# A change to a kernel

A Trainium2 kernel in Tile for eight cores. Each change is traced through the code before it is run; then its result is given, and at the end why.

## The inputs

From the reference program:

~~~python
D_MODEL = 1024
BATCH = 1
SEQ = 512
DEPTH = 1
CTX_LEN = 256
GRID_W = 64
HG_HEADS = 8
HG_DK = 128
HG_DV = 128
HG_WK = HG_HEADS * HG_DK
HG_WV = HG_HEADS * HG_DV
HG_CHUNK = 32
RT_HEADS = 8
RT_DK = D_MODEL // RT_HEADS
RT_DV = 2 * D_MODEL // RT_HEADS
RT_WK = RT_HEADS * RT_DK
RT_WV = RT_HEADS * RT_DV
RT_CHUNK = 64
ROPE_BASE = 10000.0
D_FF = ((8 * D_MODEL // 3 + 255) // 256) * 256
EPS = 1e-6
GN_EPS = 1e-5
_SPLIT_SIZES = (HG_WK, HG_WK, HG_WK, HG_WV, HG_WV, RT_WK, RT_WK, RT_WV, RT_WV, D_MODEL, D_MODEL)
D_IN = sum(_SPLIT_SIZES)
_SPLIT_POINTS = tuple(int(v) for v in np.cumsum(_SPLIT_SIZES)[:-1])
kernel_name = "hybrid_hgrn2_retention_dit_block"
_drawn_inputs = setup_float32
def setup_float32(seed: int = 0) -> dict:
    key = jax.random.key(0)
    ks = jax.random.split(key, 24)
    f32 = jnp.float32
    def nrm(k, shape, scale):
        return jax.random.normal(k, shape, f32) * scale
    gamma = 1.0 - 2.0 ** (-5.0 - jnp.arange(RT_HEADS, dtype=f32))
    theta0 = jnp.log(gamma) - jnp.log1p(-gamma)
    return {
        "x": nrm(ks[0], (BATCH, SEQ, D_MODEL), 1.0),
        "c": nrm(ks[1], (BATCH, D_MODEL), 1.0),
        "ctx": nrm(ks[2], (BATCH, CTX_LEN, D_MODEL), 1.0),
        "c_ctx": nrm(ks[3], (D_MODEL,), 1.0),
        "w_mod": nrm(ks[4], (DEPTH, D_MODEL, 6 * D_MODEL), 0.5 * D_MODEL ** -0.5),
        "b_mod": nrm(ks[5], (DEPTH, 6 * D_MODEL), 0.02),
        "norm1_w": 1.0 + nrm(ks[6], (DEPTH, D_MODEL), 0.02),
        "norm2_w": 1.0 + nrm(ks[7], (DEPTH, D_MODEL), 0.02),
        "w_in": nrm(ks[8], (DEPTH, D_MODEL, D_IN), D_MODEL ** -0.5),
        "hg_lb_fwd": nrm(ks[9], (DEPTH + 1, HG_WK), 0.1),
        "hg_lb_bwd": nrm(ks[10], (DEPTH + 1, HG_WK), 0.1),
        "hg_norm_w": 1.0 + nrm(ks[11], (DEPTH, HG_WV), 0.02),
        "rt_theta_fwd": theta0 + nrm(ks[12], (DEPTH, RT_HEADS), 0.1),
        "rt_theta_bwd": theta0 + nrm(ks[13], (DEPTH, RT_HEADS), 0.1),
        "w_proj_hgrn": nrm(ks[14], (DEPTH, HG_WV, D_MODEL), HG_WV ** -0.5),
        "w_proj_ret": nrm(ks[15], (DEPTH, RT_WV, D_MODEL), RT_WV ** -0.5),
        "w_out": nrm(ks[16], (DEPTH, D_MODEL, D_MODEL), D_MODEL ** -0.5),
        "w_ffn_gate": nrm(ks[17], (DEPTH, D_MODEL, D_FF), D_MODEL ** -0.5),
        "w_ffn_up": nrm(ks[18], (DEPTH, D_MODEL, D_FF), D_MODEL ** -0.5),
        "w_ffn_down": nrm(ks[19], (DEPTH, D_FF, D_MODEL), D_FF ** -0.5),
        "final_norm_w": 1.0 + nrm(ks[20], (D_MODEL,), 0.02),
    }
def setup_float32(seed=0):
    import zlib
    import numpy as np
    out = dict(_drawn_inputs(seed))
    spreads = {}
    factors = {'norm1_w': 8.0,
     'norm2_w': 8.0,
     'hg_lb_fwd': 8.0,
     'hg_lb_bwd': 8.0,
     'hg_norm_w': 8.0,
     'final_norm_w': 2.949}
    for name, (base, spread) in spreads.items():
        noise = np.random.default_rng([zlib.crc32(name.encode()), seed]).standard_normal(out[name].shape)
        drawn = base * np.exp(spread * noise) if base else spread * noise
        out[name] = __import__('jax').numpy.asarray(drawn.astype(out[name].dtype))
    for name, factor in factors.items():
        out[name] = (out[name] * factor).astype(out[name].dtype)
    return out
def setup_inputs():
    return {k: jnp.asarray(v).astype(jnp.bfloat16) for k, v in setup_float32(0).items()}
~~~

## The kernel

This version passes the check below. Parts that the changes do not touch are left out, as marked.

~~~python
import numpy as np
import ml_dtypes
import concourse.bass as bass
from concourse import mybir
from concourse.libnrt import PhysicalAddress, get_dma_mask_from_physical, logical_to_physical_core_id
BF = mybir.dt.bfloat16
F32 = mybir.dt.float32
U8 = mybir.dt.uint8
ACT = mybir.ActivationFunctionType
ALU = mybir.AluOpType
GROUPS = [list(range(8))]
D = 1024
L = 512
LC = 256
DFF = 2816
EPS = 1e-6
GN_EPS = 1e-5
CH = ("core_a", "core_b", "hbm")
def input_shard_spec():
    return {
        "x": (None, CH, None),
        "ctx": (None, CH, None),
        "c": (None, CH),
        "c_ctx": (CH,),
        "w_mod": (None, CH, None),
        "hg_lb_fwd": (None, CH),
        "hg_lb_bwd": (None, CH),
        "hg_norm_w": (None, CH),
        "rt_theta_fwd": (None, CH),
# ... lines 30 to 33 left out
def _consts():
# ... lines 35 to 46 left out
    for fn in (np.cos, np.sin):
        v = fn(ang).T
        row = np.concatenate([v[0:32, 0::64], np.ones((32, 8), np.float32)])
        cl = np.concatenate([np.ones((32, 64), np.float32), v[32:64, 0:64]])
        tab = np.concatenate([row, cl], axis=1)
        tabs.append(np.concatenate([tab, tab]))
    rope = np.concatenate(tabs + [rot], axis=1).astype(bf)
    return rope
def _to_root(arm):
    def phys(r):
        return logical_to_physical_core_id(arm.logical - arm.logical % 8 + r, arm.node_id_4, trn_type="TRN2")
    root = phys(0)
    masks = [get_dma_mask_from_physical(phys(r), root) for r in range(8)]
    rank = arm.logical % 8
    return rank, masks[rank], PhysicalAddress.from_phys(root, node_id=arm.node_id_4), sum(bin(m).count("1") for m in masks[1:])
def kernel(tc, ins, outs):
    nc = tc.nc
# ... lines 64 to 66 left out
    pid = nc.sync.partition_id()
    dma = nc.sync.dma_start
    V, S, P, T = nc.vector, nc.scalar, nc.gpsimd, nc.tensor
    w_in, w_mod, b_mod = ins["w_in"], ins["w_mod"], ins["b_mod"]
    def after(a, b):
        tc.add_manual_dep(
            a.ins, b.ins.name,
            mybir.DependencyInfo(mybir.DependencyClass.Sync, mybir.DependencyReason.DATA), reason="order",
        )
    cp = tc.sbuf_pool(name="const", bufs=1)
    wp = tc.sbuf_pool(name="weights", bufs=1)
    psA = tc.psum_pool(name="psA", bufs=1)
    with cp as cp, wp as wp, psA as ps:
        def mm(name="mm"):
            return ps.tile([128, 512], F32, name=name, tag="mm", bufs=3)
        def scp(name="sc"):
            return ps.tile([128, 512], F32, name=name, tag="sc", bufs=2)
        s1 = tc.sbuf_pool(name="stage1", bufs=1)
        s1p = s1.__enter__()
        win = s1p.tile([128, 8, 1664], BF, name="win")
        hT = s1p.tile([128, 8, 768], BF, name="hT")
        rope = s1p.tile([128, 2, 512], BF, name="rope")
        wm2 = s1p.tile([128, 4096], BF, name="wm2")
        dst = s1p.tile([128, 896], F32, name="dst")
        dc1 = s1p.tile([128, 640], F32, name="dc1")
        wpa = wp.tile([128, 8, D], BF, name="wpa")
        wpb = wp.tile([128, 16, D], BF, name="wpb")
        wo = wp.tile([128, 8, D], BF, name="wo")
        wg = wp.tile([128, 8, 352], BF, name="wg")
        wu = wp.tile([128, 8, 352], BF, name="wu")
        sA = tc.sbuf_pool(name="stageA", bufs=1)
        sAp = sA.__enter__()
        order_a = tc.manual_schedule(
            engines={
                mybir.EngineType.SP, mybir.EngineType.Activation, mybir.EngineType.DVE, mybir.EngineType.Pool,
                mybir.EngineType.PE,
            }
        )
        order_a.__enter__()
        xr = cp.tile([96, D], BF, name="xr")
        ct = cp.tile([128, 2], BF, name="ct")
        ident = cp.tile([128, 128], BF, name="ident")
        wm1 = sAp.tile([128, 2048], BF, name="wm1")
        rows = cp.tile([60, 128], BF, name="rows")
        fnr = cp.tile([17, 128], BF, name="fnr")
        thr = cp.tile([1, 2], BF, name="thr")
        sdma, pdma = nc.scalar.dma_start, nc.gpsimd.dma_start
        onesf = cp.tile([128, 256], F32, name="onesf")
        epsc = cp.tile([128, 2], F32, name="epsc")
        ones = cp.tile([128, 128], BF, name="ones")
        zer = sAp.tile([128, 512], BF, name="zer")
        P.memset(epsc[:, 0:1], EPS)
        P.memset(epsc[:, 1:2], GN_EPS)
        iou = sAp.tile([128, 128], mybir.dt.int32, name="iou")
        ios = sAp.tile([128, 128], mybir.dt.int32, name="ios")
        P.iota(iou[:], [[1, 128]], base=0, channel_multiplier=0)
        P.iota(ios[:], [[0, 128]], base=0, channel_multiplier=1)
        pdma(out=thr[:, 0:1], in_=ins["rt_theta_fwd"][:, :])
        pdma(out=thr[:, 1:2], in_=ins["rt_theta_bwd"][:, :])
        pdma(out=rows[56:58, :], in_=ins["hg_lb_fwd"][:, :])
        pdma(out=rows[58:60, :], in_=ins["hg_lb_bwd"][:, :])
        sdma(out=ct[:, 0:1], in_=ins["c"][0, :].rearrange("(p o) -> p o", o=1))
        sdma(out=ct[:, 1:2], in_=ins["c_ctx"][:].rearrange("(p o) -> p o", o=1))
        S.preload_act_table_set("natural_log_exp_and_others")
        npm = sAp.tile([128, 2, 128], F32, name="npm")
        n0 = sAp.tile([128, 896], F32, name="n0")
        dc2 = sAp.tile([128, 640], F32, name="dc2")
        ev1 = sAp.tile([128, 9, 32], F32, name="ev1")
        KP = ((0, 2), (2, 5), (5, 8))
        xall = [sAp.tile([128, 8, b - a, 64], BF, name=f"xall{a}") for a, b in KP]
        call = cp.tile([128, 8, 8, 32], BF, name="call")
        cc1 = tc.collective(
            replica_groups=GROUPS, shared_outs=[ev1[:, 0:8, :]] + [t[:] for t in xall] + [call[:]], sems=5
        )
        cc = cc1.__enter__()
        dma(out=xr[0:64, :], in_=ins["x"][0, :, :])
        dma(out=xr[64:96, :], in_=ins["ctx"][0, :, :])
        dma(out=rows[0:48, :], in_=b_mod[0, :].rearrange("(r c) -> r c", c=128))
        dma(out=wm1[:], in_=w_mod[0, :, 0:2048])
        dma(out=rows[48:56, :], in_=ins["norm1_w"][0, :].rearrange("(r c) -> r c", c=128))
        ctm = cp.tile([128, 2], F32, name="ctm")
        P.tensor_scalar(ctm[:], ct[:], -80.0, None, ALU.max)
        P.iota(n0[:], [[1, 896]], base=-384, channel_multiplier=-1, allow_small_or_imprecise_dtypes=True)
        P.tensor_scalar(npm[:, 0, :], n0[:, 384:512], 0.0, None, ALU.max)
        P.tensor_scalar(npm[:, 1, :], n0[:, 384:512], 0.0, None, ALU.min)
        V.memset(zer[:], 0.0)
        V.memset(ones[:], 1.0)
        V.memset(onesf[:], 1.0)
        wrm = ps.tile([128, 512], F32, name="wrm", tag="o", bufs=3)
        for q in range(9):
            T.matmul(wrm[:], zer[:, 0:128], zer[:], start=True, stop=True)
        offs = dict(hq=0, hff=1024, hfb=2048, hi=3072, hg=4096, rq=5120, rk=6144, rv=7168, rg=9216, gab=11264)
        order = ["hff", "hfb", "hq", "hi", "rv", "rk", "rq", "hg", "rg", "gab"]
        col = {}
# ... lines 161 to 164 left out
        def load_win(n, k0=0, k1=8):
            w = 256 if n in ("rv", "rg", "gab") else 128
            return dma(
                out=win[:, k0:k1, col[n] : col[n] + w],
                in_=w_in[0, 128 * k0 : 128 * k1, bass.ds(pid * w + offs[n], w)].rearrange("(k p) c -> p k c", p=128),
            )
        load_win("hff", 0, 6)
        load_win("hfb", 0, 2)
        scc = cp.tile([128, 2], BF, name="scc")
        dmy = cp.tile([128, 1], F32, name="dmy")
        ssq = cp.tile([96, 1], F32, name="ssq")
        rst = cp.tile([96, 1], F32, name="rst")
        xn = sAp.tile([96, D], BF, name="xn")
        sg1 = cp.tile([128, 2], F32, name="sg1")
        ssb = cp.tile([96, 1], F32, name="ssb")
        sqt = sAp.tile([96, 320], BF, name="sqt")
        V.tensor_tensor(iou[:], iou[:], ios[:], ALU.bitwise_xor)
        V.tensor_scalar(ident[:], iou[:], 0.0, None, ALU.is_equal)
        V.scalar_tensor_tensor(
            xn[:, 0:704], xr[:, 0:704], 1.0, xr[:, 0:704], ALU.mult, ALU.mult, accum_out=ssq[:]
        )
        S.activation(sqt[:], xr[:, 704:1024], ACT.Square, accum_out=ssb[:])
        S.activation(ssb[:], ssb[:], ACT.Identity, scale=1.0 / D, bias=epsc[0:96, 0:1])
        S.activation(sg1[:], ctm[:], ACT.Exp, scale=-1.0)
        S.activation(rst[:], ssq[:], ACT.Ln, scale=1.0 / D, bias=ssb[:, 0:1])
        S.activation(rst[:], rst[:], ACT.Exp, scale=-0.5)
        S.activation(sg1[:], sg1[:], ACT.Ln, bias=onesf[:, 0:1])
        S.activation(sg1[:], sg1[:], ACT.Exp, scale=-1.0)
        for h in range(2):
            V.tensor_scalar(xn[:, 512 * h : 512 * h + 512], xr[:, 512 * h : 512 * h + 512], rst[:, 0:1], None, ALU.mult)
        P.tensor_tensor(scc[:], ct[:], sg1[:], ALU.mult)
        xsx = sAp.tile([128, 8, 64], BF, name="xsx")
        xsc = sAp.tile([128, 8, 32], BF, name="xsc")
        ms = cp.tile([128, 32], F32, name="ms")
        m1 = scp("m1")
        tps = []
        for hf in range(4):
            tp = ps.tile([128, 2, 96], BF, name="tp", tag="mm" if hf < 3 else "o", bufs=3)
            tps.append(tp)
            for k in range(2):
                kq = 2 * hf + k
                T.transpose(tp[:, k, :], xn[:, 128 * kq : 128 * kq + 128], ident[0:96, 0:96])
        for q in range(16):
            T.matmul(m1[:, 2 * q : 2 * q + 2], wm1[:, 128 * q : 128 * q + 128], scc[:], start=True, stop=True)
        V.tensor_copy(xsx[:, 0:2, :], tps[0][:, :, 0:64])
        V.tensor_copy(xsx[:, 2:4, :], tps[1][:, :, 0:64])
        V.tensor_copy(xsx[:, 4:6, :], tps[2][:, :, 0:64])
        V.tensor_copy(xsx[:, 6:8, :], tps[3][:, :, 0:64])
        msi = V.tensor_copy(ms[:], m1[:, 0:32])
        thp = scp("thp")
        cols = cp.tile([128, 60], F32, name="cols")
        T.matmul(thp[:, 0:2], ones[0:1, :], thr[:], start=True, stop=True)
        rpt = ps.tile([128, 60], BF, name="rpt", tag="sc", bufs=2)
        T.transpose(rpt[:], rows[:], ident[0:60, 0:60])
        V.tensor_copy(cols[:], rpt[:])
        bsl = ev1[:, 8, :].rearrange("p (s k v) -> p s k v", s=2, v=2)
        V.tensor_copy(bsl[:, 0], cols[:, 0:8].unsqueeze(2).to_broadcast([128, 8, 2]))
        V.tensor_scalar(bsl[:, 1], cols[:, 8:16].unsqueeze(2).to_broadcast([128, 8, 2]), 1.0, None, ALU.add)
        xoT = cp.tile([128, 8, 64], F32, name="xoT")
        tpo = ps.tile([128, 8, 64], BF, name="tpo", tag="o", bufs=3)
        for k in range(8):
            T.transpose(tpo[:, k, :], xr[0:64, 128 * k : 128 * k + 128], ident[0:64, 0:64])
        ho = cp.tile([128, 2], F32, name="ho")
        lg = cp.tile([128, 2], F32, name="lg")
        lab = cp.tile([128, 2], F32, name="lab")
        S.activation(lab[:], thp[:, 0:2], ACT.Abs)
        S.activation(lab[:], lab[:], ACT.Exp, scale=-1.0)
        S.activation(lab[:], lab[:], ACT.Ln, bias=onesf[:, 0:1])
        V.tensor_scalar(lg[:], thp[:, 0:2], 0.0, None, ALU.min)
        S.preload_act_table_set("exp_and_others")
        V.tensor_tensor(lg[:], lg[:], lab[:], ALU.subtract)
        bias2 = cp.tile([128, 2], F32, name="bias2")
        V.tensor_scalar(bias2[:, 0:1], lg[:, 0:1], 512.0, None, ALU.mult)
        V.tensor_scalar(bias2[:, 1:2], lg[:, 1:2], 256.0, None, ALU.mult)
        nlgb = cp.tile([128, 1], F32, name="nlgb")
        V.tensor_scalar(nlgb[:], lg[:, 1:2], -1.0, None, ALU.mult)
        for hf in range(4):
            V.tensor_copy(xsc[:, 2 * hf : 2 * hf + 2, :], tps[hf][:, :, 64:96])
        wrm = ps.tile([128, 512], F32, name="wrm", tag="o", bufs=3)
        for q in range(3):
            T.matmul(wrm[:], zer[:, 0:128], zer[:], start=True, stop=True)
        for q in range(4):
            T.matmul(wrm[:], zer[:, 0:128], zer[:], start=True, stop=True)
        S.activation(dc1[:], n0[:, 0:640], ACT.Exp, scale=lg[:, 0:1], bias=bias2[:, 0:1])
        S.activation(dc2[:], n0[:, 0:640], ACT.Exp, scale=nlgb[:, 0:1], bias=bias2[:, 1:2])
        dlb = cp.tile([128, 2], F32, name="dlb")
        lbv = cols[:, 56:60].rearrange("p (d a) -> p d a", a=2)
        V.tensor_tensor(dlb[:], lbv[:, :, 1], lbv[:, :, 0], ALU.subtract)
        tho = cp.tile([128, 2], F32, name="tho")
        S.activation(tho[:], dlb[:], ACT.Tanh, scale=0.5)
        S.activation(npm[:, 0, :], npm[:, 0, :], ACT.Exp, scale=lg[:, 0:1])
        S.activation(npm[:, 1, :], npm[:, 1, :], ACT.Exp, scale=nlgb[:, 0:1])
        S.activation(dst[:, 512:896], n0[:, 512:896], ACT.Exp, scale=lg[:, 0:1])
        S.activation(dst[:, 0:384], n0[:, 0:384], ACT.Exp, scale=nlgb[:, 0:1])
        S.copy(xoT[:], tpo[:])
        incs = []
        for h in range(3):
            incs.append(cc.remote_dma_broadcast_einops(
                xall[h][:].rearrange("p r k t -> p r (k t)"),
                xsx[:, KP[h][0] : KP[h][1], :].rearrange("p k t -> p (k t)"),
                remote_sem=cc.sems[1 + h], repeat="R p f -> S p R f",
            ))
            if h == 0:
                inc_m = cc.remote_dma_broadcast_einops(ev1[:, 0:8, :], ms[:], remote_sem=cc.sems[0], repeat="R p f -> S p R f")
        inc_c = cc.remote_dma_broadcast_einops(
            call[:].rearrange("p r k t -> p r (k t)"), xsc[:].rearrange("p k t -> p (k t)"),
            remote_sem=cc.sems[4], repeat="R p f -> S p R f",
        )
        masks = cp.tile([128, 7, 128], U8, name="masks")
        for lev in range(7):
            P.tensor_scalar(masks[:, lev, :], iou[:], float(1 << lev), None, ALU.is_ge)
        cc.wait_inc(cc.sems[0], inc_m, acquire=[ev1[:, 0:8, :]])
        for h in range(3):
            cc.wait_inc(cc.sems[1 + h], incs[h], acquire=[xall[h][:]])
        cc.wait_inc(cc.sems[4], inc_c, acquire=[call[:]])
        cc1.__exit__(None, None, None)
        after(load_win("hff", 6, 8), msi)
        load_win("hfb", 2, 8)
        load_win("hq")
        ropt = cp.tile([128, 272], BF, name="ropt")
        rot = ropt[:, 144:272]
        dma(out=ropt[:], in_=roped[:])
        load_win("rk")
        load_win("rq")
        for n in ("hi", "rv"):
            load_win(n)
        dma(out=fnr[0:8, :], in_=ins["final_norm_w"][:].rearrange("(r c) -> r c", c=128))
        dma(out=fnr[8:16, :], in_=ins["norm2_w"][0, :].rearrange("(r c) -> r c", c=128))
        dma(out=fnr[16:17, :], in_=ins["hg_norm_w"][:, :])
        m1s = cp.tile([128, 2, 8, 2], F32, name="m1s")
        V.tensor_reduce(
            m1s[:].rearrange("p s k v -> p (s k v)"), ev1[:].rearrange("p r c -> p c r"),
            mybir.AxisListType.X, ALU.add,
        )
        sh1 = m1s[:, 0, :, :]
        a1 = cp.tile([128, 8, 2], F32, name="a1")
        V.tensor_tensor(a1[:], m1s[:, 1, :, :], cols[:, 48:56].unsqueeze(2).to_broadcast([128, 8, 2]), ALU.mult)
        def affine(k, v):
            t0, t1 = (0, 512) if v == 0 else (512, 768)
            dest = hT[:, k, t0:t1].rearrange("p (r t) -> p r t", r=8)
            if v == 0:
                h = 0 if k < 2 else (1 if k < 5 else 2)
                src = xall[h][:, :, k - KP[h][0], :]
            else:
                src = call[:, :, k, :]
            return (P if v == 1 and k >= 4 else V).tensor_scalar(
                dest, src, a1[:, k, v : v + 1], sh1[:, k, v : v + 1], ALU.mult, ALU.add,
            )
# ... lines 313 to 316 left out
        nho = cp.tile([128, 2], F32, name="nho")
        omho = cp.tile([128, 2], F32, name="omho")
# ... lines 319 to 321 left out
        order_a.__exit__(None, None, None)
        order_b = tc.manual_schedule(engines={mybir.EngineType.SP})
        order_b.__enter__()
        for n in ("hg", "rg", "gab"):
            load_win(n)
        dma(out=wm2[:], in_=w_mod[0, :, 2048:6144])
        for tl, nm, n, st in ((wpb, "w_proj_ret", 16, 4), (wpa, "w_proj_hgrn", 8, 4), (wo, "w_out", 8, 4)):
            src = ins[nm][0].rearrange("(k p) c -> p k c", p=128)
            for k in range(0, n, st):
                dma(out=tl[:, k : k + st, :], in_=src[:, k : k + st, :])
        dg = dst[:, 384:512]
        P.tensor_tensor(dg, npm[:, 0, :], npm[:, 1, :], ALU.mult)
        P.tensor_tensor(dg, dg, ident[:], ALU.add)
        P.tensor_tensor(dc1[:], dc1[:], dc2[:], ALU.add)
        sA.__exit__(None, None, None)
        sM = tc.sbuf_pool(name="stageM", bufs=1, reuse_waits="tile")
        s1p = sM.__enter__()
        def proj_T(n, off, t0, t1, dest):
            for k in range(8):
                T.matmul(dest, win[:, k, col[n] + off : col[n] + off + 128], hT[:, k, t0:t1], start=(k == 0), stop=(k == 7))
        tf = s1p.tile([128, 2, 512], F32, name="tf")
        kk_ = s1p.tile([128, 2, 512], BF, name="kk")
        qq = s1p.tile([128, 2, 512], BF, name="qq")
        qb = s1p.tile([128, 512], BF, name="qb")
# ... lines 346 to 351 left out
        for d_ in range(2):
            sg = s1p.tile([128, 512], F32, name="sg", tag="f32s", bufs=3)
# ... lines 354 to 371 left out
        def zig(tile_, dsz, B, t0, n):
            a = tile_[:]
            pitch = a.ap[0]
            nb = n // (2 * B)
            return bass.AP(a.tensor, a.offset + t0, [list(pitch), [2 * B, nb], [B + dsz, 2], [1, B]])
        adg = s1p.tile([128, 4, 128], BF, name="adg")
        aof = s1p.tile([128, 4, 128], BF, name="aof")
        ao2 = s1p.tile([128, 4, 256], BF, name="ao2")
        vh = s1p.tile([128, 6, 128], BF, name="vh")
        vr = s1p.tile([128, 6, 256], BF, name="vr")
        vs = cp.tile([128, 6], F32, name="vs")
        kcx = s1p.tile([128, 2, 256], BF, name="kcx")
        rkc = s1p.tile([128, 256], BF, name="rkc")
        R = {}
        gates = []
        def f_zc():
            zc = mm("zc")
            for d_, n in enumerate(("hff", "hfb")):
                proj_T(n, 0, 512, 768, zc[:, 256 * d_ : 256 * d_ + 256])
            sgc = s1p.tile([128, 2, 256], F32, name="sgc")
            S.activation(sgc[:].rearrange("p d t -> p (d t)"), zc[:], ACT.Tanh, scale=-0.5)
            R["sgc"] = sgc
        def f_scan():
            sgc = R["sgc"]
            fcx = s1p.tile([128, 2, 256], F32, name="fcx")
            kc = s1p.tile([128, 2, 256], F32, name="kc")
            gcx = s1p.tile([128, 2, 256], F32, name="gcx")
# ... lines 399 to 408 left out
            def f():
                vp = mm("vp")
                for k in range(8):
                    T.matmul(
                        vp[:, 0:384], hT[:, k, 128 * i : 128 * i + 128], win[:, k, col["hi"] : col["hi"] + 384],
                        start=(k == 0), stop=(k == 7),
                    )
                S.copy(vh[:, i, :], vp[:, 0:128])
                S.activation(vr[:, i, :], vp[:, 128:384], ACT.Copy, accum_out=vs[:, i : i + 1])
                V.tensor_scalar(vs[:, i : i + 1], vs[:, i : i + 1], -1.0 / 256, None, ALU.mult)
                V.tensor_scalar(vr[:, i, :], vr[:, i, :], vs[:, i : i + 1], None, ALU.add)
            return f
        def f_rope(n, scl):
            def f():
                pr = mm("pr")
                proj_T(n, 0, 0, 512, pr[:])
                raw = s1p.tile([128, 512], BF, name="raw", tag="bfs", bufs=5)
                S.activation(raw[:], pr[:], ACT.Copy, scale=scl)
                R["raw" + n] = raw
            return f
        def f_rot(n):
            def f():
                raw = R["raw" + n]
                pr2 = scp("pr2")
                T.matmul(pr2[:], rot, raw[:], start=True, stop=True)
                t1 = s1p.tile([128, 512], BF, name="rt1", tag="bfs", bufs=5)
                t2 = s1p.tile([128, 512], BF, name="rt2", tag="bfs", bufs=5)
                V.tensor_tensor(t1[:], raw[:], rope[:, 0, :], ALU.mult)
                V.tensor_tensor(t2[:], pr2[:], rope[:, 1, :], ALU.mult)
                r = s1p.tile([128, 512], BF, name="r" + n)
                V.tensor_tensor(r[:], t1[:], t2[:], ALU.add)
                R[n] = r
            return f
        def f_rkc():
            pk = mm("pk")
            proj_T("rk", 0, 512, 768, pk[:, 0:256])
            S.copy(rkc[:], pk[:, 0:256])
        def f_gate(n, off):
            def f():
                pg = mm("pg")
                proj_T(n, off, 0, 512, pg[:])
                g = s1p.tile([128, 512], BF, name="g", bufs=3)
                S.activation(g[:], pg[:], ACT.Silu)
                gates.append(g)
            return f
        orr = []
        def f_ret(i):
            def f():
                if not orr:
                    orr.extend(ps.tile([128, 512], F32, name="or", tag="o", bufs=3) for _ in range(2))
                pss = mm("pss")
                lhs = R["rk"][:, 128 * i : 128 * i + 128] if i < 4 else rkc[:, 128 * (i - 4) : 128 * (i - 4) + 128]
                T.matmul(pss[:], lhs, R["rq"][:], start=True, stop=True)
                at = s1p.tile([128, 512], BF, name="at", tag="bfs", bufs=5)
                dm = dst[:, 384 - 128 * i : 896 - 128 * i] if i < 4 else dc1[:, 128 - 128 * (i - 4) : 640 - 128 * (i - 4)]
                V.tensor_tensor(at[:], pss[:], dm, ALU.mult)
                R["at", i] = at
            return f
        def f_av(i):
            def f():
                for j in range(2):
                    T.matmul(
                        orr[j][:], vr[:, i, 128 * j : 128 * j + 128], R["at", i][:], start=(i == 0), stop=(i == 5)
                    )
            return f
        ms2 = cp.tile([128, 32], F32, name="ms2")
        fnc = cp.tile([128, 17], F32, name="fnc")
        hgf = fnc[:, 16:17]
        def f_fn():
            fnp = ps.tile([128, 17], BF, name="fnp", tag="sc", bufs=2)
            T.transpose(fnp[:], fnr[:], ident[0:17, 0:17])
            V.tensor_copy(fnc[:], fnp[:])
        def f_m2():
            m2 = scp("m2")
            for q in range(32):
                T.matmul(m2[:, q : q + 1], wm2[:, 128 * q : 128 * q + 128], scc[:, 0:1], start=True, stop=True)
            V.tensor_copy(ms2[:], m2[:, 0:32])
        fill = [
# ... lines 487 to 489 left out
        ]
        pd = scp("pd")
        for i in range(4):
            sl = slice(128 * i, 128 * i + 128)
            T.matmul(pd[:, sl], kk_[:, 0, sl], qb[:, sl], start=True, stop=False)
            T.matmul(pd[:, sl], kk_[:, 1, sl], qb[:, sl], start=False, stop=True)
        S.copy(adg[:].rearrange("p i t -> p (i t)"), pd[:])
        oh = ps.tile([128, 512], F32, name="oh", tag="o", bufs=3)
        tcur, tn = tf, 512
        for lev in range(9):
            B = 1 << lev
            pbs = []
            if B <= 64:
                pb = scp("pb")
                pbs.append(pb)
                pbv = pb[:].rearrange("p (j h i) -> p h j i", h=2, i=B)
                for i in range(4):
                    j0, j1 = 128 * i // (2 * B), 128 * (i + 1) // (2 * B)
                    for h in range(2):
                        qv = qq[:, h, :].rearrange("p (j h i) -> p h j i", h=2, i=B)
                        T.matmul(
                            pbv[:, h, j0:j1, :], kk_[:, 1 - h, 128 * i : 128 * i + 128], qv[:, h, j0:j1, :],
                            start=True, stop=True, skip_group_check=True,
                        )
            elif B == 128:
                pb = scp("pb")
                pbs.append(pb)
                for i in range(4):
                    h = i % 2
                    j = i ^ 1
                    T.matmul(
                        pb[:, 128 * i : 128 * i + 128], kk_[:, h, 128 * i : 128 * i + 128],
                        qq[:, 1 - h, 128 * j : 128 * j + 128], start=True, stop=True,
                    )
                S.copy(aof[:].rearrange("p i t -> p (i t)"), pb[:])
            else:
                for h in range(2):
                    pb = scp("pb")
                    for i in range(2):
                        T.matmul(
                            pb[:, 256 * i : 256 * i + 256], kk_[:, h, 256 * h + 128 * i : 256 * h + 128 * i + 128],
                            qq[:, 1 - h, 256 - 256 * h : 512 - 256 * h], start=True, stop=True,
                        )
                    S.copy(ao2[:, 2 * h : 2 * h + 2, :].rearrange("p i t -> p (i t)"), pb[:])
# ... lines 534 to 539 left out
            qz = zig(qq, 512, B, 0, 512)
            if lev < 8:
                V.tensor_tensor(kz, kz, tk, ALU.mult)
            (P if B >= 8 else V).tensor_tensor(qz, qz, tq, ALU.mult)
            if lev < 8:
                tnew = s1p.tile([128, 2, nb], F32, name=f"t{lev}")
# ... lines 546 to 548 left out
            if B <= 64:
                V.copy_predicated(
                    adg[:], masks[:, lev, :].unsqueeze(1).to_broadcast([128, 4, 128]),
                    pbs[0][:].rearrange("p (i t) -> p i t", i=4),
                )
            for f in fill[lev]:
                f()
        f_v(5)()
# ... lines 557 to 559 left out
        actx = s1p.tile([128, 2, 512], BF, name="actx")
        for i in range(2):
            pc = scp("pc")
            sl = slice(128 * i, 128 * i + 128)
            T.matmul(pc[:], kcx[:, 0, sl], qq[:, 1, :], start=True, stop=False)
            T.matmul(pc[:], kcx[:, 1, sl], qq[:, 0, :], start=False, stop=True)
            S.copy(actx[:, i, :], pc[:])
        f_av(4)()
        f_av(5)()
        for i in range(4):
            T.matmul(oh[:, 128 * i : 128 * i + 128], vh[:, i, :], adg[:, i, :], start=(i == 0), stop=False, skip_group_check=True)
        for i in range(4):
            j = i ^ 1
            T.matmul(oh[:, 128 * j : 128 * j + 128], vh[:, i, :], aof[:, i, :], start=False, stop=False, skip_group_check=True)
        for i in range(4):
            c_ = 256 if i < 2 else 0
            T.matmul(oh[:, c_ : c_ + 256], vh[:, i, :], ao2[:, i, :], start=False, stop=False, skip_group_check=True)
        for i in range(2):
            T.matmul(oh[:], vh[:, 4 + i, :], actx[:, i, :], start=False, stop=(i == 1), skip_group_check=True)
        ysend = cp.tile([128, 8, 3, 64], BF, name="ysend")
        gsend = cp.tile([128, 8, 2, 64], BF, name="gsend")
        def v8(ap):
            return ap.rearrange("p (s t) -> p s t", s=8)
        def f_sq(o):
            sq = s1p.tile([128, 512], BF, name="sq", tag="bfs", bufs=5)
            S.activation(sq[:], o[:], ACT.Square)
            return sq
        def f_pn(sqs):
            pn = mm("pn")
            for q_, sq in enumerate(sqs):
                T.matmul(pn[:], ones[:], sq[:], start=(q_ == 0), stop=(q_ == len(sqs) - 1))
            return pn
        def f_rr(grp, pn):
            n = 128 if grp == 0 else 256
            rr = s1p.tile([128, 512], BF, name="rr", bufs=2)
            S.activation(rr[:], pn[:], ACT.Abs_reciprocal_sqrt, bias=epsc[:, grp : grp + 1], scale=1.0 / n)
            return rr
        def f_y(o, rr, q_):
            y = s1p.tile([128, 512], BF, name="y", bufs=3)
            V.scalar_tensor_tensor(y[:], o[:], hgf if q_ == 0 else 1.0, rr[:], ALU.mult, ALU.mult)
            return y
        def f_send(y, q_):
            R["ylast"] = V.tensor_tensor(ysend[:, :, q_, :], v8(y[:]), v8(gates[q_][:]), ALU.mult)
# ... lines 603 to 608 left out
        def gate_mm(k0, k1):
            for k in range(k0, k1):
                T.matmul(
                    pg[:], win[:, k, col["rg"] + 128 : col["rg"] + 256], hT[:, k, 0:512], start=(k == 0), stop=(k == 7)
                )
# ... lines 614 to 617 left out
        g2 = s1p.tile([128, 512], BF, name="g", bufs=3)
# ... lines 619 to 628 left out
        ev2 = cp.tile([128, 8, 32], F32, name="ev2")
        yall = cp.tile([128, 8, 3, 64], BF, name="yall")
        gall = cp.tile([128, 8, 2, 64], BF, name="gall")
# ... lines 632 to 648 left out
        dm2 = cp.tile([128, 1], F32, name="dm2")
# ... lines 650 to 653 left out
        with s2 as sp:
            wd = [sp.tile([128, 8 if j < 2 else 6, D], BF, name=f"wd{j}") for j in range(3)]
            wsrc = ins["w_ffn_down"][0].rearrange("(r q) c -> q r c", q=352)
            def load_wd(j, r0, r1, c0=0, c1=D):
                return dma(out=wd[j][:, r0:r1, c0:c1], in_=wsrc[128 * j : 128 * j + 128, r0:r1, c0:c1])
            def load_wl(g0, g1):
                qs = [
                    dma(
                        out=wd[2][:, g, :],
                        in_=ins["w_ffn_down"][0].rearrange("(r q) c -> r q c", q=352)[:, 256 + 16 * g : 272 + 16 * g, :],
                    )
                    for g in range(g0, g1)
                ]
                return qs[0]
            def op_(name):
                return ps.tile([128, 512], F32, name=name, tag="o", bufs=3)
            def acc4(dest, w, kn, rhs, c0):
                r = None
                for c in range(4):
                    for k in range(kn):
                        q = T.matmul(
                            dest[:, 64 * c : 64 * c + 64], w[:, k, 128 * (c0 + c) : 128 * (c0 + c) + 128], rhs(k),
                            start=(k == 0), stop=(k == kn - 1),
                        )
                        r = r or q
                return r
            def c4(t):
                return t[:, 0:256].rearrange("p (c t) -> p c t", c=4)
            u1 = sp.tile([128, 8, 64], F32, name="u1")
            u2 = sp.tile([128, 8, 64], F32, name="u2")
            mg = [sp.tile([128, 4, 64], BF, name=f"mg{h}") for h in range(2)]
            after(dma(out=wg[:], in_=ins["w_ffn_gate"][0].rearrange("(k p) c -> p k c", p=128)), R["ylast"])
            wud = dma(out=wu[:], in_=ins["w_ffn_up"][0].rearrange("(k p) c -> p k c", p=128))
            after(wud, R["glast"])
            gav, gbv = (gall[:, 4 * g_ : 4 * g_ + 4].rearrange("p r j t -> p (r j) t") for g_ in range(2))
# ... lines 689 to 695 left out
            md2 = cp.tile([128, 4, 8], F32, name="md2")
            md2f = md2[:].rearrange("p s k -> p (s k)")
            V.tensor_reduce(md2f, ev2[:].rearrange("p r c -> p c r"), mybir.AxisListType.X, ALU.add)
            V.tensor_tensor(md2f, md2f, cols[:, 16:48], ALU.add)
            a2 = cp.tile([128, 8], F32, name="a2")
            V.scalar_tensor_tensor(a2[:], md2[:, 2, :], 1.0, fnc[:, 8:16], ALU.add, ALU.mult)
            g1h = cp.tile([128, 8], F32, name="g1h")
            V.tensor_scalar(g1h[:], md2[:, 0, :], 0.5, None, ALU.mult)
            g1a = cp.tile([128, 8], F32, name="g1a")
            V.tensor_tensor(g1a[:], g1h[:], a2[:], ALU.mult)
            sh2 = cp.tile([128, 8], BF, name="sh2")
            V.tensor_copy(sh2[:], md2[:, 1, :])
            xoa = sp.tile([128, 8, 64], F32, name="xoa")
# ... lines 709 to 721 left out
            for h in range(2):
                for c in range(8):
                    for k in range(4):
                        T.matmul(
                            pxs[c // 2][:, 64 * (c % 2) : 64 * (c % 2) + 64], wo[:, 4 * h + k, 128 * c : 128 * c + 128],
                            mg[h][:, k, :], start=(h == 0 and k == 0 and c % 2 == 0), stop=(h == 1 and k == 3),
                            skip_group_check=True,
                        )
            x1 = sp.tile([128, 8, 64], F32, name="x1")
            HP = ((0, 1), (1, 3), (3, 5), (5, 8))
            hpc = [0, 1, 1, 2, 2, 3, 3, 3]
            h2 = [sp.tile([128, b - a, 64], BF, name=f"h2{a}") for a, b in HP]
            def pxc(c):
                return pxs[c // 2][:, 64 * (c % 2) : 64 * (c % 2) + 64]
# ... lines 736 to 739 left out
            for c in range(8):
                V.scalar_tensor_tensor(x1[:, c, :], pxc(c), g1h[:, c : c + 1], xoT[:, c, :], ALU.mult, ALU.add)
            bp = scp("bp")
            for g_, w in enumerate((wg, wu)):
                for j in range(3):
# ... lines 745 to 750 left out
            bgu = sp.tile([128, 6], F32, name="bgu")
# ... lines 752 to 754 left out
            sq2 = sp.tile([128, 8, 64], BF, name="sq2")
            pq = scp("pq")
            for h in range(2):
                S.activation(sq2[:, 4 * h : 4 * h + 4, :], x1[:, 4 * h : 4 * h + 4, :], ACT.Square)
            r2 = sp.tile([128, 64], F32, name="r2")
            h2all = [sp.tile([128, 8, b - a, 64], BF, name=f"h2all{a}") for a, b in HP]
            r2all = sp.tile([128, 8, 64], F32, name="r2all")
            cc4 = tc.collective(replica_groups=GROUPS, shared_outs=[t[:] for t in h2all] + [r2all[:]], sems=5)
            with cc4 as cc:
# ... lines 764 to 769 left out
                for h in range(2):
                    cc.wait_inc(cc.sems[h], incs[h], acquire=[h2all[h][:]])
                order_p = tc.manual_schedule(engines={mybir.EngineType.PE})
                order_p.__enter__()
                pgt0, put0 = mm("pgt"), op_("put")
                firstg = None
                def gu0(h):
                    r = None
                    for g_ in range(2):
                        for k in range(*HP[h]):
                            q = T.matmul(
                                (pgt0, put0)[g_][:].rearrange("p (r t) -> p r t", r=8), (wg, wu)[g_][:, k, 0:128],
                                h2all[h][:, :, k - HP[h][0], :], start=(k == 0), stop=(k == 7),
                            )
                            r = r or q
                    return r
                firstg = gu0(0)
                gu0(1)
                for c in range(8):
                    T.matmul(pq[:, 0:64], ones[:], sq2[:, c, :], start=(c == 0), stop=(c == 7))
                order_p.__exit__(None, None, None)
                r2i = S.activation(r2[:], pq[:, 0:64], ACT.Abs_reciprocal_sqrt, bias=epsc[:, 0:1], scale=1.0 / D)
                dm3 = cp.tile([128, 1], F32, name="dm3")
# ... lines 793 to 801 left out
            hlast, sll, utl = [], [], []
            order_g = tc.manual_schedule(engines={mybir.EngineType.DVE})
            order_g.__enter__()
            actall = [sp.tile([128, 8 if j < 2 else 6, 64], BF, name=f"actall{j}") for j in range(3)]
            hsend = [sp.tile([128, 8, 64], BF, name=f"hsend{j}") for j in range(3)]
            for j in range(3):
# ... lines 808 to 810 left out
                else:
                    pgt, put = mm("pgt"), op_("put")
                    putb = scp("putb") if j == 2 else None
                    for dest, w, r0, r1 in (
                        ((pgt, wg, 0, 8), (put, wu, 0, 8)) if j == 1 else ((pgt, wg, 0, 8), (put, wu, 0, 4), (putb, wu, 4, 8))
# ... lines 816 to 822 left out
                gt = sp.tile([128, 512], F32, name="gt", bufs=2)
                ut = sp.tile([128, 512], BF, name="ut", bufs=2)
                sl_ = sp.tile([128, 512], BF, name="slu", bufs=2)
# ... lines 826 to 837 left out
            dm4 = cp.tile([128, 1], F32, name="dm4")
# ... lines 839 to 858 left out
            def pfc(c):
                return pfs[c // 2][:, 64 * (c % 2) : 64 * (c % 2) + 64]
            for j in range(3):
                for c in range(8):
                    nr = 8 if j < 2 else 6
                    for r in range(nr):
                        T.matmul(
                            pfc(c), wd[j][:, r, 128 * c : 128 * c + 128], actall[j][:, r, :],
                            start=(j == 0 and r == 0 and c % 2 == 0), stop=(j == 2 and r == nr - 1), skip_group_check=True,
                        )
            po = [ps.tile([64, 512], BF, name=f"po{h}", tag="sc", bufs=2) for h in range(2)]
            pr3 = mm("pr3")
            x2 = [sp.tile([128, 2, 64], F32, name=f"x2_{q}") for q in range(4)]
            x2f = [sp.tile([128, 2, 64], BF, name=f"x2f_{q}") for q in range(4)]
            sq3 = [sp.tile([128, 2, 64], BF, name=f"sq3_{q}") for q in range(4)]
            x2t = sp.tile([128, 2, 64], F32, name="x2t")
            def f_x2(q):
                for c in (2 * q, 2 * q + 1):
                    V.scalar_tensor_tensor(
                        x2[q][:, c % 2, :], pfc(c), md2[:, 3, c : c + 1], x1[:, c, :], ALU.mult, ALU.add
                    )
            def f_x2f(e, q):
                e.tensor_tensor(
                    x2f[q][:], x2[q][:], fnc[:, 2 * q : 2 * q + 2].unsqueeze(2).to_broadcast([128, 2, 64]), ALU.mult
                )
            def f_ss(q):
                for c in (2 * q, 2 * q + 1):
                    T.matmul(pr3[0:64, 0:1], sq3[q][:, c % 2, :], ones[:, 0:1], start=(c == 0), stop=(c == 7))
            def f_tr(q):
                for c in (2 * q, 2 * q + 1):
                    T.transpose(po[c // 4][:, 128 * (c % 4) : 128 * (c % 4) + 128], x2f[q][:, c % 2, :], ident[:])
            order_t = tc.manual_schedule(
                engines={mybir.EngineType.DVE, mybir.EngineType.Activation, mybir.EngineType.PE}
# ... lines 892 to 914 left out
            r3 = sp.tile([64, 1], F32, name="r3")
            S.activation(r3[:], pr3[0:64, 0:1], ACT.Abs_reciprocal_sqrt, bias=epsc[0:64, 0:1], scale=1.0 / D)
            of = [sp.tile([64, 512], BF, name=f"of{h}") for h in range(2)]
# ... lines 918 to 941 left out
~~~

## The check

Each version is built for the chip and then run in the instruction-level simulator with its race detector on. The run must end, and the outputs must be finite and agree with the reference within bounds. A version can fail by a data race, a semaphore race, a deadlock, NaN or inf, wrong values, a read of memory that it has not written, or a refusal by the build. The simulator fills memory that was never written with NaN and refuses most reads of bytes that still belong to an earlier tile. Tile gives a tile its slot at its first write; tiles of one tag take their slots in the order in which the code first writes them, while other ready work may be reordered; a deadlock over slots is found when the kernel is built. The race detector takes semaphore waits and drains, with what follows from them, as order. Queue order serves between TensorE's matmuls and transposes, except in the row-tile case below; on another engine it does not order a compute instruction's write after an earlier compute instruction's read, whatever the distance. It also counts as data races, when nothing orders them, two engines on one PSUM bank and 32-partition quadrant, reads included; two matmuls from different row tiles of one tiling mode into one bank and quadrant; and two Pool instructions in which different Q7 cores both read or both write the same 16 partitions, the cores being counted from each operand's start partition. A wait on an engine's compute instruction covers its earlier compute instructions. Most reads of SBUF or PSUM bytes last written under another tensor's name are refused, padding included.

## Change 1, to the kernel above

~~~diff
--- before.py
+++ after.py
@@ -121,13 +121,13 @@
         ios = sAp.tile([128, 128], mybir.dt.int32, name="ios")
         P.iota(iou[:], [[1, 128]], base=0, channel_multiplier=0)
         P.iota(ios[:], [[0, 128]], base=0, channel_multiplier=1)
+        pdma(out=ct[:, 1:2], in_=ins["c_ctx"][:].rearrange("(p o) -> p o", o=1))
         pdma(out=thr[:, 0:1], in_=ins["rt_theta_fwd"][:, :])
         pdma(out=thr[:, 1:2], in_=ins["rt_theta_bwd"][:, :])
-        pdma(out=rows[56:58, :], in_=ins["hg_lb_fwd"][:, :])
-        pdma(out=rows[58:60, :], in_=ins["hg_lb_bwd"][:, :])
         sdma(out=ct[:, 0:1], in_=ins["c"][0, :].rearrange("(p o) -> p o", o=1))
-        sdma(out=ct[:, 1:2], in_=ins["c_ctx"][:].rearrange("(p o) -> p o", o=1))
         S.preload_act_table_set("natural_log_exp_and_others")
+        sdma(out=rows[56:58, :], in_=ins["hg_lb_fwd"][:, :])
+        sdma(out=rows[58:60, :], in_=ins["hg_lb_bwd"][:, :])
         npm = sAp.tile([128, 2, 128], F32, name="npm")
         n0 = sAp.tile([128, 896], F32, name="n0")
         dc2 = sAp.tile([128, 640], F32, name="dc2")
@@ -141,14 +141,11 @@
         cc = cc1.__enter__()
         dma(out=xr[0:64, :], in_=ins["x"][0, :, :])
         dma(out=xr[64:96, :], in_=ins["ctx"][0, :, :])
+        dma(out=wm1[:], in_=w_mod[0, :, 0:2048])
         dma(out=rows[0:48, :], in_=b_mod[0, :].rearrange("(r c) -> r c", c=128))
-        dma(out=wm1[:], in_=w_mod[0, :, 0:2048])
         dma(out=rows[48:56, :], in_=ins["norm1_w"][0, :].rearrange("(r c) -> r c", c=128))
         ctm = cp.tile([128, 2], F32, name="ctm")
         P.tensor_scalar(ctm[:], ct[:], -80.0, None, ALU.max)
-        P.iota(n0[:], [[1, 896]], base=-384, channel_multiplier=-1, allow_small_or_imprecise_dtypes=True)
-        P.tensor_scalar(npm[:, 0, :], n0[:, 384:512], 0.0, None, ALU.max)
-        P.tensor_scalar(npm[:, 1, :], n0[:, 384:512], 0.0, None, ALU.min)
         V.memset(zer[:], 0.0)
         V.memset(ones[:], 1.0)
         V.memset(onesf[:], 1.0)
@@ -196,6 +193,10 @@
         xsx = sAp.tile([128, 8, 64], BF, name="xsx")
         xsc = sAp.tile([128, 8, 32], BF, name="xsc")
         ms = cp.tile([128, 32], F32, name="ms")
+        thp = ps.tile([128, 512], F32, name="thp", tag="o", bufs=3)
+        T.matmul(thp[:, 0:2], ones[0:1, :], thr[:], start=True, stop=True)
+        lg = cp.tile([128, 2], F32, name="lg")
+        V.tensor_scalar(lg[:], thp[:, 0:2], 0.0, None, ALU.min)
         m1 = scp("m1")
         tps = []
         for hf in range(4):
@@ -204,19 +205,17 @@
             for k in range(2):
                 kq = 2 * hf + k
                 T.transpose(tp[:, k, :], xn[:, 128 * kq : 128 * kq + 128], ident[0:96, 0:96])
+        rpt = ps.tile([128, 60], BF, name="rpt", tag="sc", bufs=2)
+        T.transpose(rpt[:], rows[:], ident[0:60, 0:60])
         for q in range(16):
             T.matmul(m1[:, 2 * q : 2 * q + 2], wm1[:, 128 * q : 128 * q + 128], scc[:], start=True, stop=True)
         V.tensor_copy(xsx[:, 0:2, :], tps[0][:, :, 0:64])
         V.tensor_copy(xsx[:, 2:4, :], tps[1][:, :, 0:64])
         V.tensor_copy(xsx[:, 4:6, :], tps[2][:, :, 0:64])
         V.tensor_copy(xsx[:, 6:8, :], tps[3][:, :, 0:64])
+        cols = cp.tile([128, 60], F32, name="cols")
+        V.tensor_copy(cols[:], rpt[:])
         msi = V.tensor_copy(ms[:], m1[:, 0:32])
-        thp = scp("thp")
-        cols = cp.tile([128, 60], F32, name="cols")
-        T.matmul(thp[:, 0:2], ones[0:1, :], thr[:], start=True, stop=True)
-        rpt = ps.tile([128, 60], BF, name="rpt", tag="sc", bufs=2)
-        T.transpose(rpt[:], rows[:], ident[0:60, 0:60])
-        V.tensor_copy(cols[:], rpt[:])
         bsl = ev1[:, 8, :].rearrange("p (s k v) -> p s k v", s=2, v=2)
         V.tensor_copy(bsl[:, 0], cols[:, 0:8].unsqueeze(2).to_broadcast([128, 8, 2]))
         V.tensor_scalar(bsl[:, 1], cols[:, 8:16].unsqueeze(2).to_broadcast([128, 8, 2]), 1.0, None, ALU.add)
@@ -225,12 +224,10 @@
         for k in range(8):
             T.transpose(tpo[:, k, :], xr[0:64, 128 * k : 128 * k + 128], ident[0:64, 0:64])
         ho = cp.tile([128, 2], F32, name="ho")
-        lg = cp.tile([128, 2], F32, name="lg")
         lab = cp.tile([128, 2], F32, name="lab")
         S.activation(lab[:], thp[:, 0:2], ACT.Abs)
         S.activation(lab[:], lab[:], ACT.Exp, scale=-1.0)
         S.activation(lab[:], lab[:], ACT.Ln, bias=onesf[:, 0:1])
-        V.tensor_scalar(lg[:], thp[:, 0:2], 0.0, None, ALU.min)
         S.preload_act_table_set("exp_and_others")
         V.tensor_tensor(lg[:], lg[:], lab[:], ALU.subtract)
         bias2 = cp.tile([128, 2], F32, name="bias2")
@@ -270,6 +267,9 @@
             call[:].rearrange("p r k t -> p r (k t)"), xsc[:].rearrange("p k t -> p (k t)"),
             remote_sem=cc.sems[4], repeat="R p f -> S p R f",
         )
+        P.iota(n0[:], [[1, 896]], base=-384, channel_multiplier=-1, allow_small_or_imprecise_dtypes=True)
+        P.tensor_scalar(npm[:, 0, :], n0[:, 384:512], 0.0, None, ALU.max)
+        P.tensor_scalar(npm[:, 1, :], n0[:, 384:512], 0.0, None, ALU.min)
         masks = cp.tile([128, 7, 128], U8, name="masks")
         for lev in range(7):
             P.tensor_scalar(masks[:, lev, :], iou[:], float(1 << lev), None, ALU.is_ge)
~~~

### Trace

1. The hunks, in order.
 - Hunk 1: the `c_ctx` load into `ct[:, 1:2]` moves to the Pool queue, ahead of the `thr` loads. The `rows[56:58]` and `rows[58:60]` loads move to the Activation queue, after the table preload.
 - Hunk 2: on SP, `wm1` goes ahead of `rows[0:48]`. `P.iota(n0...)` and the two `P.tensor_scalar(npm...)` are removed.
 - Hunk 3: `thp` changes from tag `sc` to tag `o`. Its matmul, and `lg` with its `ALU.min`, come before the `xn` transposes.
 - Hunk 4: the transpose into `rpt` goes ahead of the 16 `m1` matmuls, and the `cols` copy goes ahead of `msi`.
 - Hunk 5: the old `lg` tile and min are removed.
 - Hunk 6: the `n0` and `npm` writes return after `inc_c` and before `masks`.

2. Loads of hunk 1. Does any reader of `ct` lose its wait? `P.tensor_scalar(ctm[:], ct[:], ...)` and `P.tensor_tensor(scc[:], ct[:], sg1[:], ...)` both still follow both `ct` writes in the code, so each DMA gives them a dependency. `rows` is still covered: 0:48, 48:56, 56:58 and 58:60 make 60 partitions, all issued before `T.transpose(rpt[:], rows[:], ...)`. SP and Activation may both issue plain DMAs without a cast (BF to BF). This closes.

3. SP order in hunk 2. `wm1` and `rows` are distinct tiles, and readers wait for each DMA's own completion. Nothing depends on which goes first.

4. `thp` in tag `o`, three slots. First writes in code order are: `wrm` (slot 0), `thp` (slot 1), `tps[3]` (slot 2), `tpo`, the second `wrm`, then `or` later. `tpo` can take slot 0 once the first `wrm` is done. The second `wrm` takes slot 1 after the readers of `thp`, which are the DVE min and `S.activation(lab[:], thp[:, 0:2], ACT.Abs)`. Could PE block there for ever? Abs needs only `thp` and the earlier ACT work, which depends on `xr`, `ssq`, `ctm`, `epsc` and `onesf`; none of these needs the second `wrm`. No cycle. The operands of the matmul, `ones` and `thr`, are written by `V.memset(ones[:], 1.0)` and the two Pool loads. `lg` is written by the min before `V.tensor_tensor(lg[:], lg[:], lab[:], ALU.subtract)`.

5. Tag `sc`, two slots. `rpt` is first written before `m1`, so they take the two slots in that order, in separate banks. `rpt` is freed by the `cols` copy and `m1` by `msi`. A `first_mm` clear in one bank cannot touch the other. The next `sc` tile waits only for these two copies, which do not wait for it. `bsl` reads `cols` after its write. DVE waits for `rpt` before `msi`, and `rpt` needs only `rows` and `ident`. Closed.

6. `n0` in hunk 6. Who writes it before the first read? The ACT readers in stage A are:
 - `S.activation(dc1[:], n0[:, 0:640], ACT.Exp, ...)`
 - `S.activation(dc2[:], n0[:, 0:640], ...)`
 - `S.activation(dst[:, 512:896], n0[:, 512:896], ...)`
 - `S.activation(dst[:, 0:384], n0[:, 0:384], ...)`

 All stand above `S.copy(xoT[:], tpo[:])` and `incs = []`, and no hunk moves them. The iota now stands after `inc_c`, below `incs`. Both ACT and Pool are listed in `order_a`. Dependencies follow code order, so the iota becomes a write after these reads rather than their producer. The only other `n0` writer was the removed line. So the first access to `n0` is a read: 640 fp32 columns on 128 partitions, with nothing written under that name. A tile gains its slot at its first write, and here that comes after four reads.

7. `npm` has the same inversion. `S.activation(npm[:, 0, :], npm[:, 0, :], ACT.Exp, scale=lg[:, 0:1])` reads `npm` in place with no earlier writer; slice 1 likewise. The Pool writes then put max(n0, 0) and min(n0, 0) over the exponentials, so `P.tensor_tensor(dg, npm[:, 0, :], npm[:, 1, :], ALU.mult)` would multiply the raw distances, whose product is 0. Even with memory that held something, `dc1`, `dc2`, `dst` and `dg` would be wrong.

8. Could a wait save the order? Between the ACT reads and the iota there is none from Pool to ACT. The `wait_inc` calls come after the iota and acquire only `ev1`, `xall` and `call`. Nothing printed makes `dc1` wait for the iota.

9. Remaining place: `masks` after the moved Pool operations reads `iou`, xored on DVE long before, and is unaffected.

10. Weighing. The queue moves and the PSUM retagging close. The read of `n0` before any write is certain on every schedule, because it is fixed in code order; `npm` follows on the same queue. The forecast is a refusal as a read of unwritten memory, at the `dc1` activation. NaN spreading or a builder error over a tile with no slot is the less likely label, and wrong values come only behind these.

Verdict before the run: it reads memory that it has not written, or goes out of bounds (chance of passing: 2 in 100).

### Result

The version read memory that it had not written, or went out of bounds.

~~~text
concourse.bass_interp.WorkerFailure: Worker process crashed during simulation: 1 (exit code 1), 2 (exit code 1), 3 (exit code 1), 4 (exit code 1), 5 (exit code 1), 6 (exit code 1), 7 (exit code 1), 8 (exit code 1)
Worker 1 raised RuntimeError: Attempt to read data for sbuf tensor n0_149 (id: 31) accessed memory that's uninitialized
(The other workers' errors are in this exception's `raised`, and on stderr.)
~~~

## Trying a fix

Steps 6 and 7 found it: tensor `n0_149` in the message is `n0`, read by the `dc1` activation before hunk 6's iota. `n0` and `npm` need writers above their ACT readers; after `scc`, the Pool work still stays off the path to `scc`.

~~~diff
--- before.py
+++ after.py
@@ -191,4 +191,7 @@
             V.tensor_scalar(xn[:, 512 * h : 512 * h + 512], xr[:, 512 * h : 512 * h + 512], rst[:, 0:1], None, ALU.mult)
         P.tensor_tensor(scc[:], ct[:], sg1[:], ALU.mult)
+        P.iota(n0[:], [[1, 896]], base=-384, channel_multiplier=-1, allow_small_or_imprecise_dtypes=True)
+        P.tensor_scalar(npm[:, 0, :], n0[:, 384:512], 0.0, None, ALU.max)
+        P.tensor_scalar(npm[:, 1, :], n0[:, 384:512], 0.0, None, ALU.min)
         xsx = sAp.tile([128, 8, 64], BF, name="xsx")
         xsc = sAp.tile([128, 8, 32], BF, name="xsc")
@@ -268,7 +271,4 @@
             remote_sem=cc.sems[4], repeat="R p f -> S p R f",
         )
-        P.iota(n0[:], [[1, 896]], base=-384, channel_multiplier=-1, allow_small_or_imprecise_dtypes=True)
-        P.tensor_scalar(npm[:, 0, :], n0[:, 384:512], 0.0, None, ALU.max)
-        P.tensor_scalar(npm[:, 1, :], n0[:, 384:512], 0.0, None, ALU.min)
         masks = cp.tile([128, 7, 128], U8, name="masks")
         for lev in range(7):
~~~

The iota and both `npm` writes now precede every printed reader, so ACT waits for Pool. Pool waits at `scc` only for `sg1`, which ACT computes before `dc1`, so no cycle arises. No tile is added. The remaining risk is a second fault hidden by the first, chiefly `thp` as a further user of tag `o`; the second `wrm` needs only the `lg` min and the `lab` Abs to finish, and neither waits for it. Chance of passing: 90 in 100.

The patched version passed the check.

The run confirms that all readers of `n0` and `npm` now find their values, and that the queue moves and `thp` in tag `o` pass in this combination. The patch cures the fault; it was not run on a chip. It gives up hunk 6's placement after `inc_c`, but keeps this Pool work behind `scc`. No hunk was tested alone. That the `dc1` activation was the refused read is likely: the message names only `n0_149`.

## Why change 1 failed

The rule comes from the way Tile draws dependencies, in code order: a write placed below a read waits for that read instead of feeding it. Before the change the iota and both `npm` lines stood directly after the `ctm` line, far above the ACT readers, and that placement alone protected them.

A chip would be harmed, by the code: ACT would exponentiate whatever lay in those bytes, so `dc1`, `dc2` and `dst` would be meaningless, and `npm` would then be overwritten by the raw max and min (not run).

The trace in hindsight. Step 6 decided it: it listed the four ACT reads of `n0` and found the iota below them. From this step 10 forecast the refusal at `dc1`, likely the read that was refused.

The inversion of `npm` in step 7 holds by the code, but the failing run stopped at `n0` before it could show. The patched version removes both inversions, with the three Pool lines after `scc`.

The first result settles the doubt left in step 10: the program was built, so this was a run-time refusal rather than a builder error. The patched version passed with the moves of hunks 1 to 5 in place, which agrees with steps 2 to 5, though it tests them only together.

To carry over. When a change moves a write of a tile later in the code, list every reader on all engines that needs the values of that write, in-place updates included, and check that none of them now stands above it.
